# A change to a kernel

A Trainium2 kernel in Tile. Each change is traced through the code before it is run; then its result is given, and at the end why.

## The inputs

From the reference program:

~~~python
D_MODEL = 2048
BATCH = 1
SEQ = 512
DEPTH = 1
HEAD_DIM = 128
D_MIX = D_MODEL
FOX_HEADS = 8
NSA_HEADS = 8
NSA_KV_HEADS = 2
NSA_GROUP = NSA_HEADS // NSA_KV_HEADS
CMP_LEN = 32
CMP_STRIDE = 16
CMP_HIDDEN = 2 * HEAD_DIM
SLC_LEN = 64
SLC_TOPK = 16
WINDOW = 512
Q_BLOCK = 128
D_FF = ((8 * D_MODEL // 3 + 255) // 256) * 256
ROPE_THETA = 10000.0
NORM_EPS = 1e-6
MASK_VALUE = -1e30
SEL_BONUS = 1e6
D_IN = (3 * FOX_HEADS * HEAD_DIM + FOX_HEADS + NSA_HEADS * HEAD_DIM
        + 6 * NSA_KV_HEADS * HEAD_DIM + 3 * NSA_HEADS)
kernel_name = "hymba_fox_nsa_adaln_block"
_drawn_inputs = setup_inputs
def setup_inputs(seed: int = 0) -> dict:
    key = jax.random.key(seed)
    ks = jax.random.split(key, 24)
    f32 = jnp.float32
    nrm = lambda k, shape, s: jax.random.normal(k, shape, f32) * s
    L = DEPTH
    x = jax.random.normal(ks[0], (BATCH, SEQ, D_MODEL), f32)
    c = jax.random.normal(ks[1], (BATCH, D_MODEL), f32)
    offset = jax.random.randint(ks[2], (BATCH, 1), 0, 1024, dtype=jnp.int32)
    positions = offset + jnp.arange(SEQ, dtype=jnp.int32)[None, :]
    return {
        "x": x,
        "c": c,
        "positions": positions,
        "w_ada": nrm(ks[3], (L, D_MODEL, 6 * D_MODEL), 0.5 * D_MODEL ** -0.5),
        "b_ada": nrm(ks[4], (L, 6 * D_MODEL), 0.02),
        "norm_attn": 1.0 + nrm(ks[5], (L, D_MODEL), 0.02),
        "norm_ffn": 1.0 + nrm(ks[6], (L, D_MODEL), 0.02),
        "w_in": nrm(ks[7], (L, D_MODEL, D_IN), D_MODEL ** -0.5),
        "b_fgate": 2.0 + nrm(ks[8], (L, FOX_HEADS), 0.5),
        "cmp_pos": nrm(ks[9], (L, CMP_LEN, HEAD_DIM), 0.02),
        "w_kc1": nrm(ks[10], (L, CMP_LEN * HEAD_DIM, CMP_HIDDEN), (CMP_LEN * HEAD_DIM) ** -0.5),
        "w_kc2": nrm(ks[11], (L, CMP_HIDDEN, HEAD_DIM), CMP_HIDDEN ** -0.5),
        "w_vc1": nrm(ks[12], (L, CMP_LEN * HEAD_DIM, CMP_HIDDEN), (CMP_LEN * HEAD_DIM) ** -0.5),
        "w_vc2": nrm(ks[13], (L, CMP_HIDDEN, HEAD_DIM), CMP_HIDDEN ** -0.5),
        "beta_fox": 1.0 + nrm(ks[14], (L, FOX_HEADS * HEAD_DIM), 0.02),
        "beta_nsa": 1.0 + nrm(ks[15], (L, NSA_HEADS * HEAD_DIM), 0.02),
        "w_out": nrm(ks[16], (L, D_MIX, D_MODEL), D_MIX ** -0.5),
        "w_gate": nrm(ks[17], (L, D_MODEL, D_FF), D_MODEL ** -0.5),
        "w_up": nrm(ks[18], (L, D_MODEL, D_FF), D_MODEL ** -0.5),
        "w_down": nrm(ks[19], (L, D_FF, D_MODEL), D_FF ** -0.5),
        "final_norm": 1.0 + nrm(ks[20], (D_MODEL,), 0.02),
    }
def setup_inputs(seed=0):
    import zlib
    import numpy as np
    out = dict(_drawn_inputs(seed))
    spreads = {}
    factors = {'norm_attn': 8.0,
     'norm_ffn': 8.0,
     'cmp_pos': 8.0,
     'beta_fox': 8.0,
     'beta_nsa': 8.0,
     'final_norm': 2.878}
    for name, (base, spread) in spreads.items():
        noise = np.random.default_rng([zlib.crc32(name.encode()), seed]).standard_normal(out[name].shape)
        drawn = base * np.exp(spread * noise) if base else spread * noise
        out[name] = __import__('jax').numpy.asarray(drawn.astype(out[name].dtype))
    for name, factor in factors.items():
        out[name] = (out[name] * factor).astype(out[name].dtype)
    return out
~~~

## The kernel

This version passes the check below. Parts that the changes do not touch are left out, as marked.

~~~python
from contextlib import ExitStack
import numpy as np
import concourse.bass as bass
import concourse.tile as tile
from concourse import mybir
from concourse._compat import with_exitstack
F32 = mybir.dt.float32
F32R = mybir.dt.float32r
I32 = mybir.dt.int32
AF = mybir.ActivationFunctionType
OP = mybir.AluOpType
AX = mybir.AxisListType
P = 128
T = 512
NT = T // P
D = 2048
ND = D // P
DFF = 5632
HD = 128
FH = 8
NH = 8
EPS = 1e-6
ADW = 8
LAG = 2
LAGS = (3, 4, 5), (2, 3, 4)
R_C, R_D, R_F, R_V = 1.0, 1.2, 1.0, 0.6
SCALE = HD ** -0.5
NCMP = 31
C_QF, C_KF, C_VF, C_FL = 0, 1024, 2048, 3072
C_QN, C_KC, C_VC = 3080, 4104, 4360
C_KS, C_VS, C_KW, C_VW, C_GN = 4616, 4872, 5128, 5384, 5640
D_IN = 5664
MAGIC = 12582912.0
TWO_PI = 6.283185307179586
PI_C = 3.1415925
GC = 0.7978845608028654
K_ID, K_FRQ, K_NEG, K_ONE = 0, 128, 129, 257
K_TRI, K_CM, K_CN = 258, 770, 898
K_ALL = 1026
def _constants():
# ... lines 41 to 51 left out
    b = np.arange(32)[None, None, :]
    ok = (16 * b + 31 <= q) & (b < NCMP)
    c[:, K_CM:K_CM + P] = ok.reshape(P, P)
    c[:, K_CN:K_CN + P] = np.where(ok, np.float32(0), np.float32(-1e30)).reshape(P, P)
    return c
def _pi_parts():
    out, rest = [], TWO_PI
    for _ in range(3):
        e = 2.0 ** (np.floor(np.log2(rest)) - 7)
        v = np.floor(rest / e) * e
        out.append(float(v))
        rest -= v
    out.append(float(np.float32(rest)))
    return out
@with_exitstack
def hymba_block(ctx: ExitStack, tc: tile.TileContext, x, c, positions, w_ada, b_ada, norm_attn,
# ... lines 68 to 74 left out
    def pool(stack, name, bufs=1, **kw):
        return stack.enter_context(tc.tile_pool(name=name, bufs=bufs, **kw))
    con = pool(ctx, "con")
    act = pool(ctx, "act")
    wts = pool(ctx, "wts")
    ps = pool(ctx, "ps", space=bass.MemoryType.PSUM)
    dram = pool(ctx, "dram", space=bass.MemoryType.DRAM)
    n_uid = [0]
    def uid(s):
        n_uid[0] += 1
        return f"{s}_{n_uid[0]}"
    SETS = {"mm": 4, "s": 3, "o": 1}
    BANKS_A = ["mm"] * 4
    BANKS_B = ["s", "s", "s", "o"]
    ctx.enter_context(tc.manual_schedule(engines={mybir.EngineType.SP}))
    def bank(tag, shape=(P, T)):
        return ps.tile(list(shape), F32, tag=tag, name=uid("ps" + tag), bufs=SETS[tag])
    def split_ap(t):
        return t.bitcast(F32)
    cs = con.tile([P, K_TRI], F32, name="cs")
    nc.sync.dma_start(cs, cst[:, 0:K_TRI])
    ident = cs[:, K_ID:K_ID + P]
    one_col = cs[:, K_ONE:K_ONE + 1]
    ident_r = con.tile([P, P], F32R, name="ident_r")
    mneg_r = con.tile([P, P], F32R, name="mneg_r")
    md = ExitStack()
    mid = pool(md, "mid")
    st = ExitStack()
    early = pool(st, "early")
    st.enter_context(tc.manual_schedule())
    crow = early.tile([ND, P], F32, name="crow")
    nc.sync.dma_start(crow, c[0].rearrange("(q p) -> q p", p=P))
    xtok = {}
    for t in range(NT):
        for g in range(2):
            xt = early.tile([P, D // 2], F32, tag="adw", name=uid("xtok"), bufs=ADW)
            nc.sync.dma_start(xt, x[t * P:(t + 1) * P, g * 1024:(g + 1) * 1024])
            xtok[t, g] = xt
    rows1 = early.tile([P, P], F32, name="rows1")
# ... lines 114 to 116 left out
    rows2 = early.tile([64, P], F32, name="rows2")
# ... lines 118 to 121 left out
    posi = early.tile([P, T], I32, name="posi")
    nc.gpsimd.dma_start(posi, positions.to_broadcast([P, T]))
    bfg = con.tile([P, FH], F32, name="bfg")
    nc.gpsimd.dma_start(bfg, b_fgate.to_broadcast([P, FH]))
    sl = con.tile([P, ND], F32, name="sl")
    se = con.tile([P, ND], F32, name="se")
    b = bank("o")
    nc.tensor.transpose(b[:, 0:ND], crow, ident[0:ND, 0:ND])
    crow = b[:, 0:ND]
    nc.scalar.activation(se, crow, AF.Exp, scale=-1.0)
    nc.vector.tensor_scalar(se, se, 1.0, None, op0=OP.add)
    nc.vector.reciprocal(se, se)
    nc.vector.tensor_tensor(sl, crow, se, op=OP.mult)
    def rstd_of(ssum, n, name):
        v = con.tile([P, NT], F32, name=name)
        r = con.tile([P, NT], F32, name=name + "r")
        s = con.tile([P, NT], F32, name=name + "s")
        nc.vector.tensor_scalar(v, ssum, 1.0 / n, EPS, op0=OP.mult, op1=OP.add)
        nc.scalar.activation(s, v, AF.Sqrt)
        nc.vector.tensor_scalar(v, v, -0.5, None, op0=OP.mult)
        nc.vector.reciprocal(r, s)
        nc.vector.tensor_tensor(s, r, r, op=OP.mult)
        nc.vector.tensor_tensor(s, s, v, op=OP.mult)
        nc.vector.scalar_tensor_tensor(r, s, 1.5, r, op0=OP.add, op1=OP.mult)
        return r
    def rows_of(r, tag, s):
        b = bank(tag)
        for t in range(NT):
            nc.tensor.matmul(b[:, t * P:(t + 1) * P], r[:, t:t + 1].to_broadcast([P, P]), ident,
                             start=True, stop=True)
        nc.scalar.copy(s, b)
        return s
    ssq = con.tile([P, NT], F32, name="ssq")
    ssq4 = early.tile([P, NT, 4], F32, name="ssq4")
    xT = early.tile([P, ND, T], F32, name="xT")
    tags = BANKS_A + BANKS_B
    for t in range(NT):
        for g in range(4):
            src = xtok[t, g // 2][:, g % 2 * T:(g % 2 + 1) * T]
            b = bank(tags[(t * 4 + g) % 8], (P, 4, P))
            for i in range(4):
                nc.tensor.transpose(b[:, i, :], src[:, i * P:(i + 1) * P], ident)
            dst = xT[:, 4 * g:4 * g + 4, t * P:(t + 1) * P]
            junk = early.tile([P, T], F32, tag="mt", name=uid("junk"), bufs=2)
# ... lines 166 to 168 left out
            else:
                nc.vector.scalar_tensor_tensor(junk, src, 1.0, src, op0=OP.mult, op1=OP.mult,
                                               accum_out=ssq4[:, t, g:g + 1])
                nc.scalar.copy(dst, b)
    nc.vector.tensor_reduce(ssq, ssq4, axis=AX.X, op=OP.add)
    vec = con.tile([P, P + 64], F32, name="vec")
    b = bank("s")
    nc.tensor.transpose(b[:, 0:P], rows1, ident)
    nc.vector.tensor_copy(vec[:, 0:P], b[:, 0:P])
    b = bank("s")
    nc.tensor.transpose(b[:, 0:64], rows2, ident[0:64, 0:64])
    nc.vector.tensor_copy(vec[:, P:], b[:, 0:64])
    b_mod = vec[:, 0:96]
# ... lines 182 to 185 left out
    rstd1 = rows_of(rstd_of(ssq, D, "rs1"), "mm", early.tile([P, T], F32, name="rstd1"))
    mod = con.tile([P, 96], F32, name="mod")
    spare, n_split = [], [0]
    def load_w(parts, ct, nk=2, extra=None, src=None, width=T, bufs=3):
        halves = fetch_w(parts, ct, nk, extra, src, width, bufs)
        return halves()
    def fetch_w(parts, ct, nk=2, extra=None, src=None, width=T, bufs=3):
        pl = src or wts
        wr = pl.tile([P, nk, width], F32, tag="wr", name=uid("wr"), bufs=bufs)
        w = 0
        for part, n in parts:
            nc.sync.dma_start(wr[:, :, w:w + n], part(ct * nk * P, nk))
            w += n
        def halves(lo=nc.vector):
            n_split[0] += 1
            if spare and n_split[0] % 3 == 0:
                both = spare[0].tile([P, 2, nk, width], F32R, tag="wx", name=uid("wx"), bufs=1)
                wh, wl = both[:, 0], both[:, 1]
            else:
                wh = pl.tile([P, nk, width], F32R, tag="wh", name=uid("wh"), bufs=2)
                wl = pl.tile([P, nk, width], F32R, tag="wl", name=uid("wl"), bufs=2)
            todo = [(slice(0, w), wr[:, :, 0:w])]
            if extra is not None:
                e = extra[:, ct * nk:(ct + 1) * nk, :]
                todo.append((slice(w, w + e.shape[2]), e))
            for s, v in todo:
                nc.scalar.copy(wh[:, :, s], v)
                lo.tensor_tensor(wl[:, :, s], v, split_ap(wh)[:, :, s], op=OP.subtract)
            return wh, wl
        return halves
    def cols(wd, c0, n):
        def f(r0, nk):
            return wd[r0:r0 + nk * P, c0:c0 + n].rearrange("(k p) n -> p k n", p=P)
        return (f, n)
    def cols2(wd, c0, step, cnt, n):
        return [cols(wd, c0 + i * step, n) for i in range(cnt)]
    def mm_ws(dst, wh, wl, k, w0, ah, al, first, last):
        w = slice(w0, w0 + P)
        nc.tensor.matmul(dst, wh[:, k, w], ah, start=first, stop=False)
        nc.tensor.matmul(dst, wh[:, k, w], al, start=False, stop=False)
        nc.tensor.matmul(dst, wl[:, k, w], ah, start=False, stop=last)
    def mm_as(dst, wh, wl, ah, al, first, last, **kw):
        nc.tensor.matmul(dst, ah, wh, start=first, stop=False, **kw)
        nc.tensor.matmul(dst, al, wh, start=False, stop=False, **kw)
        nc.tensor.matmul(dst, ah, wl, start=False, stop=last, **kw)
# ... lines 231 to 246 left out
    def bank_pieces(out):
        kind, w0, n, b = out
        def ws(wh, wl, k, ahl, first, last):
            mm_ws(b, wh, wl, k, w0, *ahl, first, last)
        def tok(t):
            ts = slice(t * P, (t + 1) * P)
            def f(wh, wl, k, ahl, first, last):
                ah, al = ahl[0][:, ts], ahl[1][:, ts]
                if kind == "as":
                    mm_as(b[t][:, 0:n], wh[:, k, w0:w0 + n], wl[:, k, w0:w0 + n], ah, al, first, last)
                else:
                    pick = [v[:, k, 0:3 * P].rearrange("p (a b) -> p a b", b=P)[:, 0::2, :]
                            if kind == "as02" else v[:, k, w0:w0 + n] for v in (wh, wl)]
                    mm_as(b[t // 2][:, t % 2, :], pick[0], pick[1], ah, al,
                          first and t % 2 == 0, last, skip_group_check=True)
            return f
        return [ws] if kind == "ws" else [tok(t) for t in range(NT)]
    class Attention:
        def __init__(self):
            self.queue, self.wait, self.pv, self.credit = [], [], None, 0.0
        def step(self):
            if self.pv is not None:
                self.pv()
                self.pv = None
            if len(self.wait) >= LAG or (self.wait and not self.queue):
                it = self.wait.pop(0)
                it[1]()
                self.pv = it[2]
            if self.queue:
                it = self.queue.pop(0)
                it[0]()
                self.wait.append(it)
        def busy(self):
            return bool(self.queue or self.wait or self.pv)
        def run(self, n):
            self.credit += n
            while self.credit >= 1:
                self.credit -= 1
                if self.busy():
                    self.step()
        def drain(self):
            while self.busy():
                self.step()
    att = Attention()
    side_ada, side_cmp = [], []
    def pump(side, n):
        while n and side:
            try:
                next(side[0])
                n -= 1
            except StopIteration:
                side.pop(0)
    def ada_block(pl, sec, j, width, nj, raw, tag, bufs, pe=False):
        acc = pl.tile([P, width], F32, tag="acc", name=uid("acc"), bufs=2048 // (4 * width))
        c0 = sec * D + j * width
        src = w_ada[:, c0:c0 + width].rearrange("(q p) n -> p q n", p=P)
        n = width // P
        b = bank("mm") if pe else None
        fresh, opened = True, False
        for q0 in range(0, ND, nj):
            wr = raw.tile([P, nj, width], F32, tag=tag, name=uid("ad"), bufs=bufs)
            nc.sync.dma_start(wr, src[:, q0:q0 + nj, :])
            for q in range(nj):
                s = sl[:, q0 + q:q0 + q + 1]
                if pe and q % 2:
                    for i in range(n):
                        nc.tensor.matmul(b[:, i:i + 1], wr[:, q, i * P:(i + 1) * P], s,
                                         start=not opened, stop=False, skip_group_check=True)
                        opened = True
                elif fresh:
                    nc.vector.tensor_scalar(acc, wr[:, q, :], s, None, op0=OP.mult)
                    fresh = False
                else:
                    nc.vector.scalar_tensor_tensor(acc, wr[:, q, :], s, acc, op0=OP.mult, op1=OP.add)
            yield
        b = b or bank("mm" if pe else "s")
        for i in range(n):
            nc.tensor.matmul(b[:, i:i + 1], acc[:, i * P:(i + 1) * P], one_col, start=not opened, stop=True,
                             skip_group_check=True)
        m0 = sec * ND + j * n
        nc.vector.tensor_tensor(mod[:, m0:m0 + n], b[:, 0:n], b_mod[:, m0:m0 + n], op=OP.add)
    a_vec = con.tile([P, 2, ND], F32, name="a_vec")
    def scale_vec(which, i0, n):
        s0 = (1 if which == 0 else 4) * ND + i0
        nv = n_attn if which == 0 else n_ffn
        nc.vector.scalar_tensor_tensor(a_vec[:, which, i0:i0 + n], mod[:, s0:s0 + n], 1.0,
                                       nv[:, i0:i0 + n], op0=OP.add, op1=OP.mult)
    def act_tile(name, i):
        h = act.tile([P, T], F32R, tag="ah", name=uid(name + "h"), bufs=ND)
        l = act.tile([P, T], F32R, tag="al", name=uid(name + "l"), bufs=ND)
        return h, l
    def modulate(which, i, src, rb, pl):
        return modulate_b(*modulate_a(which, i, src, rb, pl))
    def modulate_a(which, i, src, rb, pl):
        sh = mod[:, (0 if which == 0 else 3) * ND + i:(0 if which == 0 else 3) * ND + i + 1]
        t = pl.tile([P, T], F32, tag="mt", name=uid("mt"), bufs=2)
        nc.vector.scalar_tensor_tensor(t, src, a_vec[:, which, i:i + 1], rb, op0=OP.mult, op1=OP.mult)
        h, l = act_tile("u", i)
        nc.scalar.activation(h, t, AF.Identity, bias=sh)
        return h, l, t, sh
    def modulate_b(h, l, t, sh):
        nc.vector.scalar_tensor_tensor(l, t, sh, split_ap(h), op0=OP.add, op1=OP.subtract)
        return h, l
    cosT = sinT = None
    def tables():
        nonlocal cosT, sinT
        nc.vector.tensor_copy(ident_r, ident)
        yield
        nc.vector.tensor_copy(mneg_r, cs[:, K_NEG:K_NEG + P])
        yield
        cosT = con.tile([P, T], F32, tag="cos", name="cosT")
        sinT = con.tile([P, T], F32, tag="sin", name="sinT")
        ang = posi.bitcast(F32)
        nc.vector.tensor_copy(ang, posi)
        yield
        nc.vector.tensor_scalar(ang, ang, cs[:, K_FRQ:K_FRQ + 1], None, op0=OP.mult)
        yield
        for dst, turn in ((sinT, 0.0), (cosT, 0.25)):
            kk = mid.tile([P, T], F32, tag="wx", name=uid("kk"))
            nc.vector.tensor_scalar(kk, ang, 1.0 / TWO_PI, turn, op0=OP.mult, op1=OP.add)
            yield
            nc.vector.tensor_scalar(kk, kk, MAGIC, None, op0=OP.add)
            yield
            nc.vector.tensor_scalar(kk, kk, MAGIC, None, op0=OP.subtract)
            yield
            cur = ang
            for pc in _pi_parts():
                nc.vector.scalar_tensor_tensor(dst, kk, -pc, cur, op0=OP.mult, op1=OP.add)
                cur = dst
                yield
            if turn:
                nc.vector.tensor_scalar(dst, dst, TWO_PI / 4, None, op0=OP.add)
                yield
            nc.vector.tensor_scalar(dst, dst, PI_C, -PI_C, op0=OP.min, op1=OP.max)
            yield
        for dst in (sinT, cosT):
            nc.scalar.activation(dst, dst, AF.Sin)
    S0 = [bank(t) for t in BANKS_B]
    S1 = [bank("mm") for _ in range(3)]
    p_qn = [cols(w_in, C_QN, 512)]
    p_cmp = [cols(w_in, C_KC, 512)]
# ... lines 388 to 390 left out
    NJ = ND // 2
    HJ = NJ // 2
    def w_pairs(j):
        s1 = fetch_w(p_s1, j, src=early, width=3 * P, bufs=2)
        if j < HJ:
            return [fetch_w(p_qn, j), s1]
        i = 2 * (j - HJ)
        return [fetch_w(p_cmp, i), s1, fetch_w(p_cmp, i + 1)]
    def unit(w, k, i, n, m, outs):
        return lambda: bank_pieces(("ws", m * P, P, outs[m]))[0](w[0], w[1], k, u[i], i == 0, i == n - 1)
    def units(w, pr, outs, n):
        return [unit(w, k, 2 * pr + k, n, m, outs) for k in range(2) for m in range(len(outs))]
    def keep_half():
        nonlocal part
        part = mid.tile([P, 4, T], F32, tag="wx", name="part")
        for m in range(4):
            if m % 2:
                nc.vector.tensor_copy(part[:, m, :], S0[m])
            else:
                nc.scalar.copy(part[:, m, :], S0[m])
        S0[:] = [bank(t) for t in BANKS_B]
    xsp = dram.tile([ND, P, T], F32, name="xsp")
    SLOTS = 8 * NJ
    def due(step, what):
        for n in range(7, SLOTS, 8):
            if step == n + LAGS[n == SLOTS - 1][what]:
                return n
    def on_dve(n):
        return n % 2 == 0
    tiles, accs, accs2, sums, halves, fetched, todo = {}, {}, {}, {}, {}, {}, []
    extra_work = tables()
    step = 0
    while step < SLOTS + 8 or todo:
        j, r = divmod(step, 8)
        if j < NJ:
            sec, q0 = (1, 0)[r // 4], 4 * (r % 4)
            tiles[step] = early.tile([P, 4, 256], F32, tag="adw", name=uid("ad"), bufs=ADW)
            c0 = sec * D + j * 256
            nc.sync.dma_start(tiles[step], w_ada[:, c0:c0 + 256].rearrange("(q p) n -> p q n", p=P)[:, q0:q0 + 4, :])
        if r == 2 and j < NJ:
            fetched[j] = w_pairs(j)
        n = step - 1
        if 0 <= n < SLOTS:
            key, q0 = n // 4, 4 * (n % 4)
            if q0 == 0:
                accs[key] = early.tile([P, 256], F32, tag="acc", name=uid("acc"), bufs=3)
            acc = accs[key]
            for q in (0, 1, 3) if on_dve(n) else (0, 1):
# ... lines 439 to 441 left out
                else:
                    nc.vector.scalar_tensor_tensor(acc, tiles[n][:, q, :], sc1, acc, op0=OP.mult, op1=OP.add)
            for q in (2,) if on_dve(n) else (2, 3):
                sc1 = sl[:, q0 + q:q0 + q + 1]
                if q0 + q == 2:
                    accs2[key] = early.tile([P, 256], F32, tag="acc2", name=uid("acc2"), bufs=3)
                    nc.scalar.activation(accs2[key], tiles[n][:, q, :], AF.Copy, scale=sc1)
                else:
                    tm = early.tile([P, 256], F32, tag="tm", name=uid("tm"), bufs=2)
                    nc.scalar.activation(tm, tiles[n][:, q, :], AF.Copy, scale=sc1)
                    nc.gpsimd.tensor_tensor(accs2[key], accs2[key], tm, op=OP.add)
        n = due(step, 0)
        if n is not None:
            jj = n // 8
            sums[jj] = bank("mm")
            for k2 in range(2):
                for av in (accs, accs2):
                    for i in range(2):
                        nc.tensor.matmul(sums[jj][:, 2 * k2 + i:2 * k2 + i + 1],
                                         av[2 * jj + k2][:, i * P:(i + 1) * P], one_col,
                                         start=k2 == 0 and av is accs and i == 0,
                                         stop=av is accs2, skip_group_check=True)
        n = due(step, 1)
        if n is not None:
            jj = n // 8
            for k2, sec in ((0, 1), (1, 0)):
                m0 = sec * ND + 2 * jj
                nc.vector.tensor_tensor(mod[:, m0:m0 + 2], sums[jj][:, 2 * k2:2 * k2 + 2], b_mod[:, m0:m0 + 2],
                                        op=OP.add)
            scale_vec(0, jj * 2, 2)
            pend = [modulate_a(0, i, xT[:, i, :], rstd1, early) for i in (2 * jj, 2 * jj + 1)]
        n = due(step, 2)
        if n is not None:
            u.extend([modulate_b(*h) for h in pend])
            jj = n // 8
            if jj < HJ:
                todo += units(halves[jj][0], jj, S0, ND // 2)
            if jj == HJ - 1:
                todo.append(keep_half)
            todo += units(halves[jj][1], jj, S1, ND)
        for _ in range(2 if step < 8 * HJ + LAGS[0][2] else 3):
            if todo:
                todo.pop(0)()
        if 0 < j <= NJ and r % 2 == 0 and r // 2 < len(fetched[j - 1]):
            i = r // 2
            w = fetched[j - 1][i](nc.vector if i == 1 and j > HJ else nc.gpsimd)
            halves.setdefault(j - 1, []).append(w)
            pr = 2 * (j - 1 - HJ) + i // 2
            if j > HJ and i != 1:
                todo += units(w, pr, S0, ND)
        if step >= 6:
            next(extra_work, None)
        step += 1
    for i in range(ND):
        nc.sync.dma_start(xsp[i], xT[:, i, :])
    st.close()
    at = ExitStack()
    pa = pool(at, "pa")
    pb = pool(at, "pb")
    ca = pa.tile([P, K_ALL - K_CM], F32, name="ca")
    nc.sync.dma_start(ca, cst[:, K_CM:])
    cmask, cneg = ca[:, 0:P], ca[:, P:]
    def sc_tile(name):
        return pa.tile([P, T], F32, tag="sc", name=uid(name), bufs=5)
    def pair(tag, bufs, name, shape=(P, T)):
        return (pa.tile(list(shape), F32R, tag=tag + "h", name=uid(name + "h"), bufs=bufs),
                pa.tile(list(shape), F32R, tag=tag + "l", name=uid(name + "l"), bufs=bufs))
    def roped(src, dst, scale, ct, snt, n):
        sw = sc_tile("sw")[:, 0:n]
        r = sc_tile("r")[:, 0:n]
        nc.scalar.activation(sw[0:64], src[64:128], AF.Copy, scale=scale)
        nc.scalar.activation(sw[64:128], src[0:64], AF.Copy, scale=scale)
        nc.vector.scalar_tensor_tensor(r, src, scale, ct, op0=OP.mult, op1=OP.mult)
        nc.gpsimd.tensor_tensor(sw, sw, snt, op=OP.mult)
        nc.gpsimd.tensor_tensor(r, r, sw, op=OP.add)
        h, l = dst
        nc.scalar.copy(h, r)
        nc.vector.tensor_tensor(l, r, split_ap(h), op=OP.subtract)
    def evac_pair(src, dst, scale=None):
        h, l = dst
        if scale is None:
            nc.scalar.copy(h, src)
            nc.vector.tensor_tensor(l, src, split_ap(h), op=OP.subtract)
        else:
            nc.scalar.activation(h, src, AF.Copy, scale=scale)
            nc.vector.scalar_tensor_tensor(l, src, scale, split_ap(h), op0=OP.mult, op1=OP.subtract)
    qn = {}
    kn = {}
    for key, bk in zip((("s", 0), ("s", 1), ("w", 0)), S1):
        kn[key] = pair("k", 6, "kn")
        roped(bk, kn[key], 1.0, cosT, sinT, T)
    def v_tiles():
        return (pb.tile([P, NT, 256], F32R, tag="vh", name=uid("vh"), bufs=2),
                pb.tile([P, NT, 256], F32R, tag="vl", name=uid("vl"), bufs=2))
    def v_banks():
        return [bank("mm", (P, 2, 256)) for _ in range(2)]
    def v_evac(bks):
        vt = v_tiles()
        for i in range(2):
            evac_pair(bks[i], (vt[0][:, 2 * i:2 * i + 2, :], vt[1][:, 2 * i:2 * i + 2, :]))
        return vt
    def q_tmp(name):
        return pa.tile([P, T], F32, tag="qh", name=uid(name), bufs=6)
    kch = pa.tile([P, 2, 32], F32R, name="kch")
    kcl = pa.tile([P, 2, 32], F32R, name="kcl")
    vch = pa.tile([P, 2, P], F32R, name="vch")
    vcl = pa.tile([P, 2, P], F32R, name="vcl")
    def compress(which, w1, w2d):
        A = mid.tile([P, 2, 16, 2, 32], F32, tag="wx", name=uid("cA"))
        for g in range(2):
            for s in range(2):
                nc.vector.tensor_tensor(
                    A[:, s, :, g, :], S0[2 * which + g].rearrange("p (b l) -> p l b", l=16),
                    posT[:, 16 * s:16 * s + 16].unsqueeze(2).to_broadcast([P, 16, 32]), op=OP.add)
        yield
        hb = [bank("s", (P, 2, NCMP)) for _ in range(2)]
        for l0 in range(0, 32, 2):
            wr = sc_tile("w1").rearrange("p (l n) -> p l n", n=256)
            nc.sync.dma_start(wr, w1[l0 * P:(l0 + 2) * P, :].rearrange("(l p) n -> p l n", p=P))
            for l in range(l0, l0 + 2):
                s = l // 16
                for m in range(2):
                    nc.tensor.matmul(hb[m], wr[:, l - l0, m * P:(m + 1) * P],
                                     A[:, s, l % 16, :, s:s + NCMP], start=l == 0, stop=l == 31)
            yield
        w2 = sc_tile("w2")[:, 0:2 * P].rearrange("p (m n) -> p m n", n=P)
        nc.sync.dma_start(w2, w2d.rearrange("(m p) n -> p m n", p=P))
        ht = pa.tile([P, 2, 2, 32], F32, name=f"ht{which}")
        nc.vector.memset(ht, 0.0)
        for m in range(2):
            g1 = pa.tile([P, 2, NCMP], F32, tag="g1", name=uid("g1"))
            g2 = pa.tile([P, 2, NCMP], F32, tag="g2", name=uid("g2"))
            nc.scalar.copy(g1, hb[m])
            nc.vector.tensor_tensor(g2, g1, g1, op=OP.mult)
            nc.vector.tensor_scalar(g2, g2, 0.044715 * GC, GC, op0=OP.mult, op1=OP.add)
            nc.vector.tensor_tensor(g2, g2, g1, op=OP.mult)
            nc.scalar.activation(g2, g2, AF.Tanh)
            nc.vector.tensor_scalar(g2, g2, 1.0, 0.5, op0=OP.add, op1=OP.mult)
            nc.vector.tensor_tensor(ht[:, m, :, 0:NCMP], g1, g2, op=OP.mult)
        yield
        if which == 0:
            b = bank("s", (P, 2, 32))
            for m in range(2):
                nc.tensor.matmul(b, w2[:, m, :], ht[:, m], start=m == 0, stop=m == 1)
            sw = pa.tile([P, 2, 32], F32, name="kcsw")
            kr = pa.tile([P, 2, 32], F32, name="kcr")
            nc.vector.memset(kr, 0.0)
            nc.scalar.copy(sw[0:64], b[64:128])
            nc.scalar.copy(sw[64:128], b[0:64])
            for g in range(2):
                nc.vector.tensor_tensor(kr[:, g, 0:NCMP], b[:, g, 0:NCMP], cosT[:, 31::16], op=OP.mult)
                nc.vector.tensor_tensor(sw[:, g, 0:NCMP], sw[:, g, 0:NCMP], sinT[:, 31::16], op=OP.mult)
                nc.vector.tensor_tensor(kr[:, g, 0:NCMP], kr[:, g, 0:NCMP], sw[:, g, 0:NCMP], op=OP.add)
            nc.scalar.copy(kch, kr)
            nc.vector.tensor_tensor(kcl, kr, split_ap(kch), op=OP.subtract)
        else:
            for g in range(2):
                b = bank("s", (P, P))
                for m in range(2):
                    hr = pa.tile([P, 4, 32], F32, tag="hr", name=uid("hr"), bufs=1)
                    nc.vector.tensor_copy(hr, ht[:, m, g:g + 1, :].to_broadcast([P, 4, 32]))
                    nc.tensor.matmul(b, hr.rearrange("p a b -> p (a b)"), w2[:, m, :],
                                     start=m == 0, stop=m == 1)
                evac_pair(b, (vch[:, g, :], vcl[:, g, :]))
        yield
    def z_qn(g, **kw):
        Z = [bank("mm") for _ in range(4)]
        gemm([cols(w_in, C_QN + 512 * g, 512)], u, ND, [("ws", i * P, P, Z[i]) for i in range(4)], **kw)
        for i in range(4):
            if g == 0:
                nc.vector.tensor_tensor(part[:, i, :], part[:, i, :], Z[i], op=OP.add)
            qn[4 * g + i] = pair("q", 6, "qn")
            roped(part[:, i, :] if g == 0 else Z[i], qn[4 * g + i], SCALE, cosT, sinT, T)
    z_qn(0, n_ada=1, k0=ND // 2, start=ND // 2)
    side_cmp.append(compress(0, w_kc1, w_kc2))
    side_cmp.append(compress(1, w_vc1, w_vc2))
    wsm = pa.tile([P, T], F32, tag="osum", name="wsm").rearrange("p (k n) -> p k n", n=32)
    nc.sync.dma_start(wsm[:, :, 0:8], w_in[:, C_FL:C_FL + 8].rearrange("(k p) n -> p k n", p=P))
    nc.sync.dma_start(wsm[:, :, 8:32], w_in[:, C_GN:C_GN + 24].rearrange("(k p) n -> p k n", p=P))
    bks = [bank("mm", (P, 288)) for _ in range(NT)]
    gemm(cols2(w_in, C_VS, 512, 2, P), u, ND, [("as", 0, 288, bks)], extra=wsm, n_cmp=5, n_ada=1)
    tri = sc_tile("tri")
    nc.sync.dma_start(tri, cst[:, K_TRI:K_TRI + T])
    zsm = pa.tile([P, NT, 32], F32, name="zsm")
    vn = {0: v_tiles()}
    for t in range(NT):
        nc.scalar.copy(zsm[:, t, :], bks[t][:, 256:288])
        evac_pair(bks[t][:, 0:256], (vn[0][0][:, t, :], vn[0][1][:, t, :]))
    lf = pa.tile([P, NT, 8], F32, name="lf")
    la = pa.tile([P, NT, 8], F32, name="la")
    lb = pa.tile([P, NT, 8], F32, name="lb")
    nc.vector.tensor_tensor(lf, zsm[:, :, 0:8], bfg[:, None, :].to_broadcast([P, NT, 8]), op=OP.add)
    nc.scalar.activation(la, lf, AF.Abs)
    nc.scalar.activation(la, la, AF.Exp, scale=-1.0)
    nc.scalar.activation(la, la, AF.Ln, bias=1.0)
    nc.vector.tensor_scalar(lb, lf, 0.0, None, op0=OP.min)
    nc.vector.tensor_tensor(lf, lb, la, op=OP.subtract)
    gate = pa.tile([P, NT, 24], F32, name="gate")
    nc.scalar.activation(gate, zsm[:, :, 8:32], AF.Exp, scale=-1.0)
    nc.vector.tensor_scalar(gate, gate, 1.0, None, op0=OP.add)
    nc.vector.reciprocal(gate, gate)
    b = bank("s")
    for t in range(NT):
        nc.tensor.matmul(b[0:8, t * P:], lf[:, t, :], tri[:, 0:T - t * P],
                         start=t == 0, stop=t == NT - 1)
    cumd = dram.tile([8, 4, T], F32, name="cumd")
    cum = [pa.tile([8, T], F32R, tag="sc", name=f"cum{i}", bufs=5) for i in range(4)]
    nc.scalar.copy(cum[0], b[0:8, :])
    nc.vector.tensor_tensor(cum[1], b[0:8, :], split_ap(cum[0]), op=OP.subtract)
    for i in range(2):
        nc.vector.tensor_scalar(cum[2 + i], split_ap(cum[i]), -1.0, None, op0=OP.mult)
    for i in range(4):
        nc.gpsimd.dma_start(cumd[:, i, :], split_ap(cum[i]))
    side_ada.extend(ada_block(pa, sec, j, 512, 2, wts, "wr", 3) for sec in (2, 3, 4) for j in range(4))
    pump(side_cmp, 1000)
    spare.append(mid)
    osp = dram.tile([FH + NH, P, T], F32, name="osp")
    osum = {}
    def branch_items(qp, kp, vp, v0, gcol, bias, pv_done, obank, first, pre=None):
        box = {}
        def score(t):
            def f():
                n = (t + 1) * P
                qs = slice(t * P, n)
                s = bank("s")[:, 0:n]
                nc.tensor.matmul(s, qp[0][:, qs], kp[0][:, 0:n], start=True, stop=False)
                nc.tensor.matmul(s, qp[0][:, qs], kp[1][:, 0:n], start=False, stop=False)
# ... lines 669 to 673 left out
                mx = pa.tile([P, 1], F32, tag="mx", name=uid("mx"), bufs=4)
                ls = pa.tile([P, 1], F32, tag="ls", name=uid("ls"), bufs=4)
                nc.vector.tensor_reduce(mx, s, axis=AX.X, op=OP.max, negate=True)
                p = sc_tile("p")[:, 0:n]
                nc.scalar.activation(p, s, AF.Exp, bias=mx, accum_out=ls)
                nc.vector.reciprocal(ls, ls)
# ... lines 680 to 684 left out
        def flip(t):
            def f():
                if t == 0:
                    for c in "hl":
                        box[c] = pb.tile([P, 3 * NT + 1, P], F32R, tag="pt" + c, name=uid("pt"), bufs=1)
                tb = bank("s", (P, NT, P))
                for k in range(t + 1):
                    nc.tensor.transpose(tb[:, k, :], box["p", t][:, k * P:(k + 1) * P], ident)
                evac_pair(tb[:, 0:t + 1, :], [box[c][:, t:4 * t + 1:3, :] for c in "hl"])
            return f
        def pv():
            if first:
                obank["o"] = bank("o")
                if pre is not None:
                    pre(obank["o"])
            n = 3 * NT
            for i, (vi, pi, k) in enumerate([(vi, 0, k) for k in range(NT) for vi in range(2)]
                                            + [(0, 1, k) for k in range(NT)]):
                nc.tensor.matmul(obank["o"][:, k * P:], vp[vi][:, k, v0:v0 + P],
                                 box["hl"[pi]][:, 4 * k:3 * k + NT, :], start=first and pre is None and i == 0,
                                 stop=pv_done is not None and i == n - 1)
            if pv_done is not None:
                pv_done(obank["o"])
        return [(score(t), flip(t), pv if t == NT - 1 else None) for t in range(NT)]
    def head_out(grp, h):
        def f(ob):
            o = sc_tile("o")
            nc.scalar.copy(o, ob)
            nc.scalar.dma_start(osp[8 * grp + h], o)
            if h == 0:
                osum[grp] = [pa.tile([P, T], F32, tag="osum", name=f"osum{grp}")]
                nc.scalar.activation(osum[grp][0], ob, AF.Square)
                return
            sq = sc_tile("sq")
            nc.scalar.activation(sq, ob, AF.Square)
            if grp == 0 and h == FH - 1:
                osum[grp].append(sq)
            else:
                nc.gpsimd.tensor_tensor(osum[grp][0], osum[grp][0], sq, op=OP.add)
        return f
    def sum_rstd(tiles, n, tag, name):
        b = bank(tag)
        for i, a in enumerate(tiles):
            for t in range(NT):
                nc.tensor.matmul(b[:, t:t + 1], a[:, t * P:(t + 1) * P], one_col, start=i == 0 and t == 0,
                                 stop=i == len(tiles) - 1, skip_group_check=True)
        return rstd_of(b[:, 0:NT], n, name)
    def nsa_items(g):
        box = {}
        def score(t):
            def f():
                qs = slice(t * P, (t + 1) * P)
                sb = bank("s", (P, 4, 32))
                for i in range(4):
                    q = qn[4 * g + i]
                    nc.tensor.matmul(sb[:, i, :], q[0][:, qs], kch[:, g, :], start=True, stop=False)
                    nc.tensor.matmul(sb[:, i, :], q[0][:, qs], kcl[:, g, :], start=False, stop=False)
                    nc.tensor.matmul(sb[:, i, :], q[1][:, qs], kch[:, g, :], start=False, stop=True)
                p = sc_tile("pc")[:, 0:P].rearrange("p (h b) -> p h b", b=32)
                mneg = cneg[:, 32 * t:32 * t + 32][:, None, :].to_broadcast([P, 4, 32])
                mone = cmask[:, 32 * t:32 * t + 32][:, None, :].to_broadcast([P, 4, 32])
                nc.vector.tensor_tensor(p, sb, mneg, op=OP.add)
                m4 = pa.tile([P, 4], F32, tag="m4", name=uid("m4"), bufs=2)
                nc.vector.tensor_reduce(m4, p, axis=AX.X, op=OP.max)
                nc.vector.tensor_tensor(p, p, m4.unsqueeze(2).to_broadcast([P, 4, 32]), op=OP.subtract)
                nc.scalar.activation(p, p, AF.Exp)
                nc.vector.tensor_tensor(p, p, mone, op=OP.mult)
                nc.vector.tensor_reduce(m4, p, axis=AX.X, op=OP.add)
                nc.vector.tensor_scalar(m4, m4, 1e-30, None, op0=OP.max)
                nc.vector.reciprocal(m4, m4)
# ... lines 755 to 758 left out
        def flip(t):
            def f():
                if t == 0:
                    box["c"] = pair("k", 6, "pc")
                qs = slice(t * P, (t + 1) * P)
                tb = bank("s", (P, P))
                nc.tensor.transpose(tb, box["p", t].rearrange("p h b -> p (h b)"), ident)
                evac_pair(tb, (box["c"][0][:, qs], box["c"][1][:, qs]))
            return f
        items = [(score(t), flip(t), None) for t in range(NT)]
        def cmp_pv(i):
            def f(ob):
                r = slice(32 * i, 32 * i + 32)
                pch, pcl = box["c"]
                nc.tensor.matmul(ob, vch[r, g, :], pch[r, :], start=True, stop=False)
                nc.tensor.matmul(ob, vch[r, g, :], pcl[r, :], start=False, stop=False)
                nc.tensor.matmul(ob, vcl[r, g, :], pch[r, :], start=False, stop=False)
            return f
# ... lines 777 to 783 left out
    bks = v_banks()
    bkk = bank("mm")
    gemm(cols2(w_in, C_VS + P, 256, 3, P), u, ND, [("ws", P, P, bkk), ("as02", 0, 2 * P, bks)],
         n_ada=1, n_att=R_C)
    kn["w", 1] = pair("k", 6, "kn")
    roped(bkk, kn["w", 1], 1.0, cosT, sinT, T)
    vn[1] = v_evac(bks)
# ... lines 791 to 793 left out
    L = R = None
    y = {}
    def mix_chunk(src, i, rb):
        nc.vector.scalar_tensor_tensor(src, src, beta[:, i:i + 1], rb, op0=OP.mult, op1=OP.mult)
        h, l = act_tile("y", i)
        nc.scalar.copy(h, src)
        eng = nc.gpsimd if i % 2 else nc.vector
        eng.tensor_tensor(l, src, split_ap(h), op=OP.subtract)
        y[i] = (h, l)
    def reload(i):
        o = sc_tile("or")
        nc.sync.dma_start(o, osp[i])
        return o
    def mix_nsa():
        while "r" not in rs_n:
            yield
        rb = rows_of(rs_n["r"], "s", q_tmp("rbn"))
        yield
        for h in range(NH):
            mix_chunk(reload(8 + h), 8 + h, rb)
            yield
    side_mix = [mix_nsa()]
    def mix_hook(ct):
        if ct >= 1:
            pump(side_mix, 1 if ct == 1 else 2)
    for pr in range(4):
        Z = [bank("mm") for _ in range(4)]
# ... lines 821 to 823 left out
        for i in range(2):
            q = pair("q", 6, "qf")
            evac_pair(Z[i], q, SCALE)
            k = pair("k", 6, "kf")
            evac_pair(Z[2 + i], k)
            qk.append((q, k))
        bks = v_banks()
# ... lines 831 to 833 left out
        if pr % 2 == 0:
            L = con.tile([P, T], F32R, tag="cos", name=uid("L"))
            R = con.tile([P, T], F32R, tag="sin", name=uid("R"))
# ... lines 837 to 852 left out
    def out_group(i0, n, tags):
        Z = [bank(t) for t in tags[:n]]
        return [cols(w_out, i0 * P, n * P)], y, ND, [("ws", m * P, P, Z[m]) for m in range(n)]
# ... lines 856 to 858 left out
    att.drain()
    rb = rows_of(sum_rstd(osum[0], FH * HD, "o", "rsf"), "o", q_tmp("rbf"))
    fox = order[8:]
    def fox_hook(ct):
        for h in fox[2 * ct:2 * ct + 2]:
            mix_chunk(reload(h), h, rb)
    g1 = out_group(4, 2, BANKS_B)
    gemm(*g1, order=order, n_ada=1, k1=8, hook=fox_hook)
    pump(side_ada, 1000)
    spare.clear()
# ... lines 869 to 872 left out
    hT = [pf.tile([P, T], F32, name=f"hT{i}") for i in range(ND)]
    def add_sq(src, i, acc, name):
        if i == 0:
            acc.append(pf.tile([P, T], F32, tag="osum", name=name))
            nc.scalar.activation(acc[0], src, AF.Square)
            return
        sq = pf.tile([P, T], F32, tag="sq", name=uid("sq"), bufs=3)
        nc.scalar.activation(sq, src, AF.Square)
        if i < ND - 2:
            nc.gpsimd.tensor_tensor(acc[0], acc[0], sq, op=OP.add)
        else:
            acc.append(sq)
    def res_add(i0, Z, sec, acc, name):
        for m in range(len(Z)):
            i = i0 + m
            nc.vector.scalar_tensor_tensor(hT[i], Z[m], mod[:, sec * ND + i:sec * ND + i + 1], hT[i],
                                           op0=OP.mult, op1=OP.add)
            if acc is not None:
                add_sq(hT[i], i, acc, name)
    hsum = []
    for i0, n, g in ((0, 4, g0), (4, 2, g1), (6, 4, BANKS_A), (10, 4, BANKS_B), (14, 2, BANKS_A)):
        k0 = 8 if i0 < 6 else 0
        if i0 >= 6:
            g = out_group(i0, n, g)
        def x_hook(ct):
            if ct == k0 // 2 + 2:
                for i in range(i0, i0 + n):
                    nc.sync.dma_start(hT[i], xsp[i])
        gemm(*g, order=order, k0=k0, hook=x_hook)
        res_add(i0, [o[3] for o in g[3]], 2, hsum, "hsum")
    scale_vec(1, 0, ND)
    rb = rows_of(sum_rstd(hsum, D, "mm", "rs2"), "mm", pf.tile([P, T], F32, tag="osum", name="rb2"))
    u2 = [modulate(1, i, hT[i], rb, pf) for i in range(ND)]
    side_ada.extend(ada_block(pf, 5, j, 512, 2, wts, "wr", 3) for j in range(4))
    phases = [range(0, 3), range(3, 6), range(6, 9), range(9, 11)]
    fsum = []
    which = [0]
    def banks4():
        which[0] ^= 1
        return [bank(t) for t in (BANKS_A if which[0] else BANKS_B)]
    for ph in phases:
        a = []
        for g in ph:
            G = banks4()
            gemm([cols(w_gate, 512 * g, 512)], u2, ND, [("ws", m * P, P, G[m]) for m in range(4)], n_ada=1)
            sg = []
            for m in range(4):
                s = pf.tile([P, T], F32, tag="sg", name=uid("sg"), bufs=5)
                nc.scalar.activation(s, G[m], AF.Silu)
                sg.append(s)
            U = banks4()
            gemm([cols(w_up, 512 * g, 512)], u2, ND, [("ws", m * P, P, U[m]) for m in range(4)], n_ada=1)
            for m in range(4):
                nc.vector.tensor_tensor(sg[m], sg[m], U[m], op=OP.mult)
                h = pf.tile([P, T], F32R, tag="fh", name=uid("fh"), bufs=12)
                l = pf.tile([P, T], F32R, tag="fl", name=uid("fl"), bufs=12)
                nc.scalar.copy(h, sg[m])
                nc.vector.tensor_tensor(l, sg[m], split_ap(h), op=OP.subtract)
                a.append((h, l))
        nk = 4 * len(ph)
        for g in range(4):
            Z = banks4()
# ... lines 935 to 940 left out
    for t in range(NT):
        for g in range(4):
            b = bank(tags[(t * 4 + g) % 8])
            for i in range(4):
                nc.tensor.transpose(b[:, i * P:(i + 1) * P], hT[4 * g + i][:, t * P:(t + 1) * P], ident)
            ot = pf.tile([P, T], F32, tag="sg", name=uid("ot"), bufs=5)
            if g % 2:
                nc.vector.tensor_scalar(ot, b, rf[:, t:t + 1], None, op0=OP.mult)
            else:
                nc.scalar.activation(ot, b, AF.Copy, scale=rf[:, t:t + 1])
            nc.sync.dma_start(out[t * P:(t + 1) * P, g * T:(g + 1) * T], ot)
    ft.close()
_INS = ["x", "c", "positions", "w_ada", "b_ada", "norm_attn", "norm_ffn", "w_in", "b_fgate", "cmp_pos",
        "w_kc1", "w_kc2", "w_vc1", "w_vc2", "beta_fox", "beta_nsa", "w_out", "w_gate", "w_up", "w_down",
        "final_norm"]
def kernel(**inputs):
# ... lines 957 to 960 left out
    for name in _INS + ["cst"]:
        a = _constants() if name == "cst" else np.ascontiguousarray(inputs[name])
        arrays[f"in_{name}_dram"] = a
        args.append(nc.dram_tensor(f"in_{name}_dram", a.shape, mybir.dt.from_np(a.dtype),
                                   kind="ExternalInput").ap())
    args.append(nc.dram_tensor("out_0_dram", (1, T, D), F32, kind="ExternalOutput").ap())
# ... lines 967 to 971 left out
~~~

## The check

Each version is built for the chip and then run in the instruction-level simulator with its race detector on. The run must end, and the outputs must be finite and agree with the reference within bounds. A version can fail by a data race, a semaphore race, a deadlock, NaN or inf, wrong values, a read of memory that it has not written, or a refusal by the build. The simulator fills memory that was never written with NaN and refuses most reads of bytes that still belong to an earlier tile. Tile gives a tile its slot at its first write; tiles of one tag take their slots in the order in which the code first writes them, while other ready work may be reordered; a deadlock over slots is found when the kernel is built.

## Change 1, to the kernel above

~~~diff
--- before.py
+++ after.py
@@ -547,37 +547,51 @@
     vch = pa.tile([P, 2, P], F32R, name="vch")
     vcl = pa.tile([P, 2, P], F32R, name="vcl")
     def compress(which, w1, w2d):
-        A = mid.tile([P, 2, 16, 2, 32], F32, tag="wx", name=uid("cA"))
-        for g in range(2):
-            for s in range(2):
+        hb = bank("s", (P, 256))
+        for s in range(2):
+            if s == 0:
+                both = mid.tile([P, 2, 16, 64], F32R, tag="wx", name=uid("cA"))
+                A = both[:, 0], both[:, 1]
+            else:
+                A = [pb.tile([P, 3 * NT + 1, P], F32R, tag="pt" + c, name=uid("cA"), bufs=1)
+                     .rearrange("p a b -> p (a b)")[:, 0:1024].rearrange("p (l b) -> p l b", b=64) for c in "hl"]
+            for g in range(2):
+                raw = sc_tile("cr").rearrange("p (l b) -> p l b", b=32)
                 nc.vector.tensor_tensor(
-                    A[:, s, :, g, :], S0[2 * which + g].rearrange("p (b l) -> p l b", l=16),
+                    raw, S0[2 * which + g].rearrange("p (b l) -> p l b", l=16),
                     posT[:, 16 * s:16 * s + 16].unsqueeze(2).to_broadcast([P, 16, 32]), op=OP.add)
-        yield
-        hb = [bank("s", (P, 2, NCMP)) for _ in range(2)]
-        for l0 in range(0, 32, 2):
-            wr = sc_tile("w1").rearrange("p (l n) -> p l n", n=256)
-            nc.sync.dma_start(wr, w1[l0 * P:(l0 + 2) * P, :].rearrange("(l p) n -> p l n", p=P))
-            for l in range(l0, l0 + 2):
-                s = l // 16
-                for m in range(2):
-                    nc.tensor.matmul(hb[m], wr[:, l - l0, m * P:(m + 1) * P],
-                                     A[:, s, l % 16, :, s:s + NCMP], start=l == 0, stop=l == 31)
+                evac_pair(raw, [v[:, :, 32 * g:32 * g + 32] for v in A])
             yield
+            for l0 in range(16 * s, 16 * s + 16, 2):
+                wr = sc_tile("w1")
+                nc.sync.dma_start(wr.rearrange("p (l n) -> p l n", n=256),
+                                  w1[l0 * P:(l0 + 2) * P, :].rearrange("(l p) n -> p l n", p=P))
+                w = pair("k", 6, "w1")
+                evac_pair(wr, w)
+                for l in range(l0, l0 + 2):
+                    for ai, wi in ((0, 0), (1, 0), (0, 1)):
+                        nc.tensor.matmul(hb[0:63], A[ai][:, l % 16, s:s + 63],
+                                         w[wi][:, (l - l0) * 256:(l - l0 + 1) * 256],
+                                         start=l == 0 and ai == wi, stop=l == 31 and wi == 1)
+                yield
         w2 = sc_tile("w2")[:, 0:2 * P].rearrange("p (m n) -> p m n", n=P)
         nc.sync.dma_start(w2, w2d.rearrange("(m p) n -> p m n", p=P))
         ht = pa.tile([P, 2, 2, 32], F32, name=f"ht{which}")
         nc.vector.memset(ht, 0.0)
+        g1 = sc_tile("g1")[0:63, 0:256]
+        g2 = sc_tile("g2")[0:63, 0:256]
+        nc.scalar.copy(g1, hb[0:63])
+        nc.vector.tensor_tensor(g2, g1, g1, op=OP.mult)
+        nc.vector.tensor_scalar(g2, g2, 0.044715 * GC, GC, op0=OP.mult, op1=OP.add)
+        nc.vector.tensor_tensor(g2, g2, g1, op=OP.mult)
+        nc.scalar.activation(g2, g2, AF.Tanh)
+        nc.vector.tensor_scalar(g2, g2, 1.0, 0.5, op0=OP.add, op1=OP.mult)
+        nc.vector.tensor_tensor(g2, g1, g2, op=OP.mult)
+        yield
+        b = bank("s", (P, 2, 64))
         for m in range(2):
-            g1 = pa.tile([P, 2, NCMP], F32, tag="g1", name=uid("g1"))
-            g2 = pa.tile([P, 2, NCMP], F32, tag="g2", name=uid("g2"))
-            nc.scalar.copy(g1, hb[m])
-            nc.vector.tensor_tensor(g2, g1, g1, op=OP.mult)
-            nc.vector.tensor_scalar(g2, g2, 0.044715 * GC, GC, op0=OP.mult, op1=OP.add)
-            nc.vector.tensor_tensor(g2, g2, g1, op=OP.mult)
-            nc.scalar.activation(g2, g2, AF.Tanh)
-            nc.vector.tensor_scalar(g2, g2, 1.0, 0.5, op0=OP.add, op1=OP.mult)
-            nc.vector.tensor_tensor(ht[:, m, :, 0:NCMP], g1, g2, op=OP.mult)
+            nc.tensor.transpose(b[:, m, 0:63], g2[:, m * P:(m + 1) * P], ident[0:63, 0:63])
+            nc.vector.tensor_copy(ht[:, m, :, 0:NCMP], b[:, m].rearrange("p (g b) -> p g b", b=32)[:, :, 0:NCMP])
         yield
         if which == 0:
             b = bank("s", (P, 2, 32))
~~~

### Trace

1. The diff, hunk by hunk.
- `hb`: two `[P, 2, 31]` banks of tag `s` become one `[P, 256]` bank of tag `s`, named before any read of `S0`.
- `A`: the `wx` fp32 tile becomes an F32R high/low pair per `s`: in `wx` for `s == 0`, in `pth`/`ptl` of `pb` for `s == 1`.
- `raw`: a new `sc` tile per `(s, g)`, written from `S0[2*which+g]`. Those reads are now split over the two trips of `s`.
- The first `yield` moves after the reads of each `s`. `w1` weights go `sc` -> `pair("k", 6, "w1")` -> three matmuls.
- The GELU runs on `[63, 256]` in `sc` tiles, then two transposes into an `s` bank, then copies into `ht`.

2. Do the shapes of the new product agree? `A[ai][:, l % 16, s:s+63]` is a stationary operand of 63 columns, and `w[wi]` streams 256. The output `hb[0:63]` is 63 x 256, 1 KiB per partition, inside one bank. Row j reads column j+s. Row b of group 0 (b <= 30) reads b+s <= 31, and row 32+b reads 32+b+s <= 63. Row 31 mixes groups, and the later slice `[:, :, 0:NCMP]` skips it. The columns are the right ones.

3. Accumulation flags: start needs `l == 0 and ai == wi`, which only (0,0) meets. Stop needs `l == 31 and wi == 1`, which is the last product. There is one group in the bank, so no other `first_mm` clears its bits.

4. Sizes of the new A tiles. `both` is 2\*16\*64\*4 = 8192 B, the same as `part` and the old A. The `pt` tiles hold 13\*128 = 1664 elements, and 1024 are used. Their name and shape match `flip`, so the tags do not grow. All 64 columns are written by the two `g` trips. `flip` writes indices 0..6, 8, 9 and 12, and `pv` reads just those, so nothing of the old A is needed there.

5. GELU and transposes: `g1` and `g2` are rows 0..62, all written by the matmuls. `b[:, m, 0:63]` is written, and the copy reads columns 0..30 and 32..62 of each half. `ht` column 31 stays at the memset zero. GpSimd has no part here, so no PSUM operand is on it.

6. PSUM slots. `SETS` gives tag `s` three slots. After `keep_half`, `S0[:] = [bank(t) for t in BANKS_B]` puts S0[0], S0[1] and S0[2] in all three `s` slots and S0[3] in `o`. These carry the KC/VC products. S0[2] stays until `compress(1, ...)` reads it. Can `hb` of `compress(0)` get a slot at its first write, the matmul with `l == 0`? In the old code every read of S0[0] and S0[1] came before the first write of `hb`, so two slots were free. Now S0[0] and S0[1] are read once more in the `s == 1` trip, after that matmul in code order. So `hb` cannot start until the `s == 1` read of S0[0] or S0[1] has run.

7. Can that read be pulled ahead? Only SP is under `manual_schedule` at this point, since the full one left with `st.close()`. The read is a VectorE op, and a different tag's first write does not hold it directly. But its destination `raw` is an `sc` tile. Tag order forces its first write after the `sc` tiles before it: raw(0,0), raw(0,1), then `wr` for l0 = 0, 2, ..., 14. The question becomes whether eight `wr` tiles can pass without any matmul on `hb`.

8. The `k` slots: `pair("k", 6, ...)` has 6. `kn["s",0]`, `kn["s",1]` and `kn["w",0]` were written from S1 and hold three, as attention keys. Their branch calls are in left-out lines, but the `vn[0]` that group 0 needs is evacuated only after this `gemm`. Three pairs remain.

9. By hand:
- raw(0,0) and raw(0,1) are written, evacuated to `both`, and freed.
- `wr` l0=0, 2 and 4 are loaded and evacuated into the three free k pairs. Their `sc` slots are freed, and the pairs wait for matmuls.
- `wr` l0=6 is loaded. Its `evac_pair` needs a fourth pair, which is freed only after the matmuls of l0=0 on `hb`.
- `wr` l0=8, 10, 12 and 14 are loaded. With l0=6 that makes five `sc` tiles, and `bufs=5` is full.
- raw(1,0) needs a sixth `sc` slot, which nothing frees.

10. The cycle closes: matmul l=0 needs an `s` bank; the bank needs raw(1,0)'s read of S0[0]; raw(1,0) needs an `sc` slot; that slot needs the evacuation of `wr` l0=6; that needs a k pair; that pair needs matmul l=0. The count is exact: one more free pair would evacuate l0=6 and leave a slot for raw(1,0). Could something else give up an `s` bank? S0[2] goes only with `compress(1)`, which `pump` starts after `compress(0)`, and the `o` slot is another tag.

11. Do the left-out lines of `gemm` alter this? They decide how often `pump` steps the generator, not the order within it. `pump(side_cmp, 1000)` runs the rest at the latest. Other `sc` users could only take slots, not add any.

12. Remaining places. `compress(1)` reusing `wx` and `pt` waits only for matmuls earlier in code. The `w2` path and `which == 0` code keep their operands. Whether an odd stationary width of 63 in F32R has a rule, the Trainium skill does not say, and no verdict rests on it.

13. Forecast: the values look right, but the slots do not. `hb` is first written while all three `s` banks still await later reads, and the only way to reorder is blocked by full `sc` and `k` tags. This holds on every order that keeps the first writes of a tag in code order, so the build should find a deadlock over slots before anything runs.

Verdict before the run: it deadlocks (chance of passing: 4 in 100).

### Result

The version deadlocked.

~~~text
DeadlockException: Deadlock detected!
Tile R_1060_5383 (needed by I-5385, InstMemset from kernel.py::852) is waiting for a slot of tag 'sin' of pool 'con' (bufs=1); all of that tag's slots are held by sinT_374.
Tile L_1059_5382 (needed by I-5384, InstMemset from kernel.py::851) is waiting for a slot of tag 'cos' of pool 'con' (bufs=1); all of that tag's slots are held by cosT_373.
Tile pss_401_1903 (needed by I-1919, InstMatmult from kernel.py::573) is waiting for a slot of tag 's' of pool 'ps' (bufs=3); all of that tag's slots are held by pss_217_977, pss_218_978, pss_219_979.
Tile w1h_415_1951 (needed by I-1953, InstTensorCopy from kernel.py::523) is waiting for a slot of tag 'kh' of pool 'pa' (bufs=6); all of that tag's slots are held by knh_350_1678, knh_354_1689, knh_358_1700, w1h_406_1915, w1h_409_1927, w1h_412_1939.
Tile cr_434_2044 (needed by I-2045, InstTensorTensor from kernel.py::560) is waiting for a slot of tag 'sc' of pool 'pa' (bufs=5); all of that tag's slots are held by w1_414_1949, w1_420_1994, w1_423_2006, w1_426_2018, w1_429_2030.
If the tiles on a line above must be live at the same time, raise bufs= for their tag or give some of them another tag.
  line 981, in kernel: with tile.TileContext(nc) as tc:
~~~

## Trying a fix

Steps 6 to 10 found this: `pss_401_1903` is `hb`, barred by `pss_217_977` to `pss_219_979`; `w1h_415_1951` is the fourth weight pair and `cr_434_2044` is raw(1,0). The repair must put both `s` trips' `S0` reads before the first `hb` matmul in code.

~~~diff
--- before.py
+++ after.py
@@ -549,4 +549,5 @@
     def compress(which, w1, w2d):
         hb = bank("s", (P, 256))
+        AS = []
         for s in range(2):
             if s == 0:
@@ -562,5 +563,7 @@
                     posT[:, 16 * s:16 * s + 16].unsqueeze(2).to_broadcast([P, 16, 32]), op=OP.add)
                 evac_pair(raw, [v[:, :, 32 * g:32 * g + 32] for v in A])
-            yield
+            AS.append(A)
+        yield
+        for s, A in enumerate(AS):
             for l0 in range(16 * s, 16 * s + 16, 2):
                 wr = sc_tile("w1")
~~~

All four `raw` tiles now precede every `wr`, so `S0[0]` and `S0[1]` leave two `s` slots while `S0[2]` keeps one. `wx` and `pth`/`ptl` are separate tags, so holding both A pairs adds no space; three `k` pairs then cycle. Each generator has 20 yields instead of 21. The remaining risk is what the deadlock hid: the 63-column F32R operand, or a value fault. The printed shapes and sums speak against the last. Chance of passing: 84 in 100.

The patched version passed the check.

The run confirms that the patch cures the deadlock and that the 63-column operand and the values pass; the patched version was not run on a chip. "The repair must put" is too strong: it is enough that the late read of `S0[0]` or of `S0[1]` can run before that matmul. The split into `A` pairs and `hb` stay. Given up: within one `compress`, the `w1` loads no longer stand between the two halves' `raw` tiles in `sc` order.

## Why change 1 failed

The rule is Tile's: a tile gets its slot at its first write, and within one tag the first writes keep code order. A read that is the first write of its destination tile may run ahead of earlier code only while that destination can get a slot. Before the change, every read of `S0[0]` and `S0[1]` stood ahead of the first `hb` matmul and wrote straight into `A`, so neither the `sc` nor the `k` tag stood between those reads and their banks.

On a chip. The build stops while the instructions are being ordered, so no program exists and nothing reaches a chip.

The trace in hindsight. The forecast was right, and by the reported cause. Steps 6 to 10 decided it, and the message lists the holders that they count; only its `L` and `R` lines were not foretold. Those are likely consequences, since `cosT` and `sinT` are read later in `compress(0)`. Recounted, the 8192 B of `both`, the 1664 elements of a `pt` tile, the `flip` indices and the 63 rows of `hb` all hold.

One detail of step 4 is false: the new tiles take `name=uid("cA")`, while `flip` uses `uid("pt")`. What matches is the tag, the shape and `bufs=1`, so its conclusion that the tags do not grow stands.

Steps 8 and 11 touched left-out lines; the message confirms the three `knh` holders. The deadlock itself said nothing of the 63-column stationary operand of step 12, but the patched version keeps it and passes the check.

To carry over. When a change moves the last reads of a tile behind the first write of another tile of the same full tag, count whether those reads can still run ahead, including the slots of their destination's tag, which are handed out in code order.
